# A change to a kernel

A Trainium2 kernel in raw Bass. Each change is traced through the code before it is run; then its result is given, and at the end why.

## The inputs

From the reference program:

~~~python
D_MODEL = 1024
BATCH = 1
SEQ = 1024
DEPTH = 1
CHUNK = 64
N_META = 16
HEAD_DIM = 64
SB_HEADS = 8
SWA_HEADS = 8
SWA_KV_HEADS = 2
SWA_GROUP = SWA_HEADS // SWA_KV_HEADS
SB_WIDTH = SB_HEADS * HEAD_DIM
SWA_WIDTH = SWA_HEADS * HEAD_DIM
SWA_KV_WIDTH = SWA_KV_HEADS * HEAD_DIM
MIX_WIDTH = SB_WIDTH + SWA_WIDTH
IN_WIDTH = 3 * SB_WIDTH + SWA_WIDTH + 2 * SWA_KV_WIDTH
IN_SPLITS = (SB_WIDTH, 2 * SB_WIDTH, 3 * SB_WIDTH, 3 * SB_WIDTH + SWA_WIDTH,
             3 * SB_WIDTH + SWA_WIDTH + SWA_KV_WIDTH)
SB_BLOCK = 128
WINDOW = 128
WINDOW_CHUNKS = WINDOW // CHUNK
ROPE_THETA = 10000.0
PEER_HEADS = 8
PEER_N_KEYS = 128
PEER_N_EXPERTS = PEER_N_KEYS * PEER_N_KEYS
PEER_KEY_DIM = 128
PEER_HALF = PEER_KEY_DIM // 2
PEER_TOPK = 16
PEER_TOKEN_BLOCK = 128
RMS_EPS = 1e-6
kernel_name = 'hybrid_stickbreak_swa_sink_peer_block'
_drawn_inputs = setup_inputs
def setup_inputs(seed: int = 0) -> dict:
    key = jax.random.key(seed)
    ks = jax.random.split(key, 16)
    f32 = jnp.float32
    nrm = lambda k, shape, s: jax.random.normal(k, shape, f32) * s
    return {
        'x': nrm(ks[0], (BATCH, SEQ, D_MODEL), 1.0),
        'meta_tokens': nrm(ks[1], (N_META, D_MODEL), 1.0),
        'ln_mix': 1.0 + nrm(ks[2], (DEPTH, D_MODEL), 0.02),
        'w_in': nrm(ks[3], (DEPTH, D_MODEL, IN_WIDTH), D_MODEL ** -0.5),
        'sb_out_norm': 1.0 + nrm(ks[4], (DEPTH, SB_WIDTH), 0.02),
        'swa_out_norm': 1.0 + nrm(ks[5], (DEPTH, SWA_WIDTH), 0.02),
        'sinks': nrm(ks[6], (DEPTH, SWA_HEADS), 0.5),
        'w_out': nrm(ks[7], (DEPTH, MIX_WIDTH, D_MODEL), MIX_WIDTH ** -0.5),
        'ln_ffn': 1.0 + nrm(ks[8], (DEPTH, D_MODEL), 0.02),
        'peer_query': nrm(ks[9], (DEPTH, D_MODEL, PEER_HEADS * PEER_KEY_DIM), D_MODEL ** -0.5),
        'peer_sub_keys': nrm(ks[10], (DEPTH, PEER_HEADS, 2, PEER_N_KEYS, PEER_HALF), PEER_HALF ** -0.5),
        'expert_u': nrm(ks[11], (DEPTH, PEER_N_EXPERTS, D_MODEL), D_MODEL ** -0.5),
        'expert_v': nrm(ks[12], (DEPTH, PEER_N_EXPERTS, D_MODEL), 0.1),
        'final_norm': 1.0 + nrm(ks[13], (D_MODEL,), 0.02),
    }
def setup_inputs(seed=0):
    import zlib
    import numpy as np
    out = dict(_drawn_inputs(seed))
    spreads = {}
    factors = {'sb_out_norm': 17.387,
     'swa_out_norm': 16.875,
     'sinks': 8.0,
     'ln_ffn': 30.244,
     'final_norm': 7.559}
    for name, (base, spread) in spreads.items():
        noise = np.random.default_rng([zlib.crc32(name.encode()), seed]).standard_normal(out[name].shape)
        drawn = base * np.exp(spread * noise) if base else spread * noise
        out[name] = __import__('jax').numpy.asarray(drawn.astype(out[name].dtype))
    for name, factor in factors.items():
        out[name] = (out[name] * factor).astype(out[name].dtype)
    return out
~~~

## The kernel

This version passes the check below. Parts that the changes do not touch are left out, as marked.

~~~python
from contextlib import ExitStack
import numpy as np
import concourse.bass as bass
# ... lines 4 to 9 stand in the diff
P = 128
D = 1024
SEQ = 1024
META = 16
HD = 64
HEADS = 8
PAIRS = HEADS // 2
DC = D // P
NT = SEQ // P
# ... lines 19 to 26 left out
QSCALE = HD ** -0.5
NKEYS = 128
NEXP = NKEYS * NKEYS
TOPK = 16
PH = 8
K = PH * TOPK
NEG = -1e30
NB = 9
GRP = 2
NG = K // GRP
HALF = P // GRP
# ... lines 38 to 43 left out
NC = _at
# ... lines 45 to 48 left out
GW = 2 * P
# ... lines 50 to 87 left out
QA, KA, QB, VA, KV = range(5)
# ... lines 89 to 118 left out
PARTS = [((0, 1), (1, 2), (2, 4), (4, 6), (6, 8))] + [((0, 4), (4, 8))] * (NT - 1)
def part_number(t, i):
    return sum(len(parts) for parts in PARTS[:t]) + i + 1
ONE_MORE, NARROW, WIDE = 43, 56, STREAM_BLOCKS * NG
RING = [8, 7, 0, 4, 5, 6, 2, 3]
SLOT, BEFORE, _free = [], [], list(RING)
# ... lines 125 to 133 left out
    BEFORE.append(max((at for at in range(max(0, _G - NB), _G) if SLOT[at] == SLOT[_G]), default=None))
VISIT = [SLOT[:G + 1].count(slot) for G, slot in enumerate(SLOT)]
TILES = [0, 1, NT] + list(range(2, NT))
NA = 16
CUT = (NKEYS - NA) * NKEYS
DENSE = (4, 5, 6)
# ... lines 140 to 164 stand in the diff
    return sum(x not in DENSE for x in range(t))
GAINS = []
# ... lines 167 to 177 left out
C_WM = C_IOTA + NC
# ... lines 179 to 187 left out
    def link(self, instruction):
        self.n += 1
        instruction.then_inc(self.semaphore, 1)
        self.engine.wait_ge(self.semaphore, self.n)
# ... lines 192 to 196 left out
def block_program(nc, x, meta, w_chunks, w_v, consts, rope_cs, w_out, sinks, w_query, keys_t, experts, dense_u, counts, out):
    with ExitStack() as ctx:
        def sb(name, words):
            return ctx.enter_context(nc.sbuf_tensor(name, [P, words], F32))
        def sem(name):
            return ctx.enter_context(nc.semaphore(name))
        def scratch(name, shape):
            return nc.dram_tensor(name, shape, F32, kind="Internal").ap()
        def parts(region, sizes):
            at, views = 0, []
            for words in sizes:
                views.append(region[:, at:at + words])
                at += words
            return views
        def grid(view, a):
            return view.rearrange("p (a n) -> p a n", a=a)
        ps = ctx.enter_context(nc.psum_tensor("ps", [P, 8, 512], F32))
        cst = sb("cst", C_ALL)
        ident = cst[:, C_ID:C_ID + P]
# ... lines 216 to 224 left out
        ident64 = cst[:, C_ID64:C_ID64 + HALF]
        stage_v = sb("stage", D)
        oa_v = sb("oa", 2 * PAIRS * P)
        keysT_v = sb("keysT", PH * NKEYS)
        keysT = grid(keysT_v, PH)
        r_uv = sb("r_uv", NB * 2 * D)
        uv = grid(r_uv[:, :], NB)
# ... lines 232 to 241 left out
        r_wo = sb("r_wo", DC * D)
        wout = grid(r_wo[:, :], DC)
        r_wq = sb("r_wq", DC * D)
        wq = grid(r_wq[:, :], DC)
        wv = r_wq[:, 0:DC * VW].rearrange("p (c i n) -> p c i n", c=DC, i=PAIRS)
        stream_chunk_v = sb("stream_chunk", D)
# ... lines 248 to 257 left out
        gid_v = sb("gid", 2 * P)
        gid = [grid(view, GRP) for view in (gid_v[:, 0:P], gid_v[:, P:2 * P], cst[:, C_WM:C_WM + P])]
# ... lines 260 to 270 left out
        half = TOPK // 2 * NC
# ... lines 272 to 290 left out
        gates, gn3 = (g0, g1), grid(gn, PH)
# ... lines 292 to 303 left out
        nssq, nr = actv[:, 0:NT + 1], actv[:, NT + 1:2 * NT + 2]
        facc = ssb_v[:, 2 * 512:4 * 512].rearrange("p (u h n) -> p u h n", u=2, h=2)
        q_first, (k_first_v,) = grid(hnn, PAIRS), parts(r_wk[:, TOP_AT:], [PAIRS * (GW + META)])
# ... lines 307 to 328 stand in the diff
        def chunk_home(c):
            return wchunk[CHUNK_HOME[c]]
# ... lines 331 to 386 left out
        hnT_done, hnT_kept, qT_done, qT_kept, key_done, key_kept = (
            sem("hnT_done"), sem("hnT_kept"), sem("qT_done"), sem("qT_kept"), sem("key_done"),
            sem("key_kept"))
        gate_in, gate_exp, routed = sem("gate_in"), sem("gate_exp"), sem("routed")
        rows_in = [sem(f"rows_in{i}") for i in range(NB)]
        idx_ready, dotted, diag_ready, rows_used = (
            sem("idx_ready"), sem("dotted"), sem("diag_ready"), sem("rows_used"))
        hs_in = sem("hs_in")
        routes_ready, routes_out, hn_out, part_out = sem("routes_ready"), sem("routes_out"), sem("hn_out"), sem("part_out")
# ... lines 396 to 404 stand in the diff
            sem("h2_copied"), sem("h2_free"), sem("h3_ready"), sem("h3_squared"), sem("out_ready"),
            sem("out_done"))
# ... lines 407 to 415 left out
        def _(sp_eng):
            e = sp_eng
            def load_x(n):
                rows = x[n * P:n * P + P, :] if n < NT else meta
                e.dma_start(xt_of[n][0:rows.shape[0], :], rows).then_inc(x_in[n], 16)
# ... lines 421 to 437 left out
            e.dma_start(grid(r_wq[:, 0:DC * VW], DC), w_v).then_inc(wv_in, 16)
# ... lines 439 to 514 left out
            def store_routes(t):
                i = dense_of(t)
                e.wait_ge(routes_ready, i + 1)
                e.dma_start(route_dram[i, :, 0, :], idxf).then_inc(routes_out, 16)
                e.dma_start(route_dram[i, :, 1, :], gn).then_inc(routes_out, 16)
            def load_routes(i):
                e.dma_start(table_of[i][:, 0:2, :], route_dram[i]).then_inc(table_in, 16)
            def load_dense(n):
                if n >= DB:
                    if n - DB < NA:
                        e.wait_ge(dots_done, n - DB + 1)
                    else:
                        e.wait_ge(dense_used, n - DB - NA + 1)
                a = n % NA
                if n < NA:
                    e.dma_start(dense[n % DB].rearrange("p (c k) -> p c k", c=DC), dense_u[a]).then_inc(chunk_in[n % DB], 16)
                else:
                    e.dma_start(dense[n % DB], experts[CUT + P * a:CUT + P * a + P, D:2 * D]).then_inc(chunk_in[n % DB], 16)
# ... lines 533 to 604 left out
            for b in range(NT):
# ... lines 606 to 620 left out
                elif b + 2 < NT:
                    gate(e, "sp", mix_done, 4 * b + 8)
                    load_window(b + 2)
# ... lines 624 to 641 stand in the diff
                load_dense(n)
            e.wait_ge(idx_ready, part_number(NT - 1, 1))
            e.wait_ge(part_out, 16 * (ND - 1))
            for i in range(ND - 1):
# ... lines 646 to 657 left out
        def _(pool):
# ... lines 659 to 688 left out
            def gathers_of(b, late=None):
                for k in range(K):
# ... lines 691 to 705 left out
                    if b in DENSE:
                        g.indirect_dma_start(uv[:, SLOT[G], :], None, experts,
                                             bass.IndirectOffsetOnAxis(idx[b % 2][:, k:k + 1], 0),
                                             bounds_check=CUT - 1, oob_is_err=False
                                             ).then_inc(rows_in[SLOT[G]], 16)
                    else:
                        g.indirect_dma_start(uv[:, SLOT[G], :], None, experts,
                                             bass.IndirectOffsetOnAxis(idx[b % 2][:, k:k + 1], 0)
                                             ).then_inc(rows_in[SLOT[G]], 16)
# ... lines 715 to 721 left out
        def _(act):
# ... lines 723 to 743 left out
            def keep_values(k):
# ... lines 745 to 753 left out
                else:
                    a.activation(vall[0:rows, n, 0:512], ps[0:rows, 7, :], ACT.Copy)
                    own_values = (vown[:, :], vall[:, 1, 512:VW])[k]
                    a.activation(own_values, ps[0:rows, 6, 0:P], ACT.Copy).then_inc(v_kept, 1)
            for k in range(5):
                square_rows(k)
            def keep_piece(i):
                m, p, tb, c = PIECES[i]
                scale = QSCALE if m in (QA, QB) else 1.0
# ... lines 763 to 785 left out
            def bank(u, r, c0, r0=0):
# ... lines 787 to 811 left out
            def late_weights(b, first, u):
# ... lines 813 to 817 left out
                a.activation(lw[u % 2][0:r, :, c0:GW], bank(u, r, c0), ACT.Exp).then_inc(lw_ready, 1)
            def tile_step(step, t):
# ... lines 820 to 831 left out
                elif step == "ob":
                    act.wait_ge(ob_done, t + 1)
                    a.activation(sq[:, 4:8, :], grid(ps[:, 6, :], 4), ACT.Square)
                    a.activation(ob[:, :, :], grid(ps[:, 6, :], 4), ACT.Copy).then_inc(ob_kept, 1)
# ... lines 836 to 862 left out
                elif step == "q0":
                    act.wait_ge(qT_done, 1)
                    a.activation(qT[:, 0, :], ps[:, 7, 0:P], ACT.Copy).then_inc(q0_kept, 1)
                elif step == "key0":
                    act.wait_ge(key0_read, 1)
                    a.activation(s_all[:, 0, :], ps[:, 1, 0:P], ACT.Copy)
                    a.activation(s_all[:, PH, :], ps[:, 7, 0:P], ACT.Copy).then_inc(key0_kept, 1)
                elif step[0] == "qT":
                    i = step[1]
                    act.wait_ge(qT_done, PH * t + 4 * i + 4)
# ... lines 873 to 881 left out
                elif step[0] == "gexp":
                    h0, h1 = PARTS[t][step[1]]
                    act.wait_ge(gate_in, part_number(t, step[1]))
                    a.activation(gn[:, TOPK * h0:TOPK * h1], gn[:, TOPK * h0:TOPK * h1], ACT.Exp).then_inc(gate_exp, 1)
            at0 = {9: ["exp", ("V", 0)], 10: ["pT"], 11: [("V", 1)], 13: [("V", 2)], 14: ["ob"], 16: ["ob_r2"], 19: ["oa", "r2"],
                   20: ["h2sq"], 22: ["hnT"], 23: ["q0", "key0"], 24: [("gexp", 0)]}
            for s in range(NS + 1):
# ... lines 889 to 910 left out
                if FIRST_AT <= s < FIRST_AT + DC:
# ... lines 912 to 915 left out
                    last = a.activation(wout[:, c, :], wout[:, c, :], ACT.Copy, scale=mixgain[:, c:c + 1])
                    if c in (7, 1, 3):
                        last.then_inc(wout_scaled, 1)
            at = {5: "exp", 8: "pT", 10: "ob", 11: "oa", 13: "r2", 16: "h2sq", 19: "hnT", 24: ("qT", 0),
                  26: ("keys", 0), 28: ("qT", 1), 30: ("keys", 1), 50: ("gexp", 0)}
# ... lines 921 to 944 stand in the diff
                    act.wait_ge(close_added, i + 1)
                    link(a.activation(qT_v[:, :], closing[i], ACT.Square, accum_out=rs[:, 2 * i:2 * i + 1]))
                    rsqrt_of(rs[:, 2 * i + 1:2 * i + 2], rs[:, 2 * i:2 * i + 1], D).then_inc(close_squared, 1)
            def finish(b):
# ... lines 949 to 952 left out
                link(a.activation(qT_v[:, :], rows, ACT.Square, accum_out=r4[:, 0:1]))
                if b < NT - 1:
                    log_exp_table()
                rsqrt_of(r4[:, 1:2], r4[:, 0:1], D).then_inc(h3_squared, 1)
            def experts_of(b, more, late=None):
# ... lines 958 to 981 stand in the diff
                        log_exp_table()
                        for u in late_units(late, n - WEIGHTS[late]):
# ... lines 984 to 991 left out
        def _(dve):
# ... lines 993 to 1044 left out
            def bank(u, r, c0, r0=0):
# ... lines 1046 to 1124 left out
            def tile_step(step, t):
                if step == "rope":
                    k0 = META if t else 0
# ... lines 1128 to 1162 left out
                elif step == "ob_add":
# ... lines 1164 to 1168 left out
                    for i, bank in ((0, 6), (1, 0)):
                        v.scalar_tensor_tensor(out=hg[:, i, :], in0=ps[:, bank, :], scalar=r2[:, 1:2], in1=hg[:, i, :],
                                               op0=ALU.mult, op1=ALU.add).then_inc(ob_added, 1)
# ... lines 1172 to 1185 left out
                elif step == "h2":
# ... lines 1187 to 1191 left out
                    v.scalar_tensor_tensor(out=hg, in0=ps[:, 4:6, :], scalar=r2[:, 1:2], in1=hg,
                                           op0=ALU.mult, op1=ALU.add).then_inc(h2_ready, 1)
# ... lines 1194 to 1202 left out
                elif step[0] in ("scores", "numbers"):
                    h0, h1 = PARTS[t][step[1]]
                    heads, second = slice(h0, h1), slice(PH + h0, PH + h1)
# ... lines 1206 to 1209 left out
                elif step[0] == "gate":
                    h0, h1 = PARTS[t][step[1]]
# ... lines 1212 to 1215 left out
                    if (t, step[1]) == (0, 0):
                        look_up(0, 1, 1, eq_ssb)
                        spread(idx[0], idxf, TOPK // 2, TOPK).then_inc(idx_ready, 1)
                    else:
                        spread(idx[t % 2], idxf, TOPK * h0, TOPK * h1).then_inc(idx_ready, 1)
                elif step[0] == "routed":
                    h0, h1 = PARTS[t][step[1]]
                    heads = slice(h0, h1)
                    dve.wait_ge(gate_exp, part_number(t, step[1]))
# ... lines 1225 to 1228 left out
                    if t in DENSE:
# ... lines 1230 to 1234 left out
                        spread(gates[t % 2], gn_kept, TOPK * h0, TOPK * h1).then_inc(routed, 1)
                    else:
                        spread(gates[t % 2], gn, TOPK * h0, TOPK * h1).then_inc(routed, 1)
# ... lines 1238 to 1241 left out
                elif step[0] == "open":
# ... lines 1243 to 1250 left out
                    heads, second = slice(0, 1), slice(PH, PH + 1)
# ... lines 1252 to 1256 left out
                    spread(idx[0], idxf, 0, TOPK // 2).then_inc(idx_half, 1)
# ... lines 1258 to 1261 left out
                elif step[0] == "look":
                    h = step[1]
                    if h == 0 and t - 1 in DENSE:
                        dve.wait_ge(routes_out, 32 * dense_of(t - 1) + 32)
# ... lines 1266 to 1271 left out
            at_first = {1: "rope", 5: "mask", 7: "norm", 12: "pT", 18: "r2", 19: "h2", 21: "hn", 35: ("scores", 0),
                        36: ("numbers", 0), 49: ("gate", 0), 52: ("routed", 0)}
            for h in range(4):
                at.update({(27, 28, 30, 31)[h]: ("top", h), 36 + 4 * h: ("pick", h)})
                at_first.update({(30, 31, 33, 34)[h]: ("top", h), 37 + 3 * h: ("best", h), 38 + 3 * h: ("look", h)})
# ... lines 1277 to 1282 stand in the diff
                         13: [("top", 4)], 14: [("routed", 2), ("top", 5)], 15: [("scores", 3), ("numbers", 3)],
                         16: [("best", 4), ("best", 5)], 17: [("look", 4)], 18: [("look", 5)],
                         20: [("gate", 3), ("top", 6)], 22: [("top", 7)],
                         23: [("scores", 4), ("numbers", 4)], 24: [("routed", 3)], 25: [("best", 6), ("best", 7)],
                         26: [("look", 6)], 27: [("look", 7)], 28: [("gate", 4)], 32: [("routed", 4)]}
# ... lines 1288 to 1309 left out
            def add_rows(b):
                dve.wait_ge(rows_used, K * b + K + NB)
                hg = grid(hs if b == NT - 1 else h2cur[:, :], 2)
                v.tensor_tensor(hg, ps[:, 0:2, :], hg, ALU.add).then_inc(h3_ready, 1)
            def finish(b):
# ... lines 1315 to 1319 left out
                for h in range(2 if b == NT - 1 else 1):
                    part = slice(h, h + 1) if b == NT - 1 else slice(0, 2)
                    v.scalar_tensor_tensor(out=hg[:, part, :], in0=hg[:, part, :], scalar=r4[:, 1:2],
                                           in1=ps[:, g0 + part.start:g0 + part.stop, :], op0=ALU.mult, op1=ALU.mult
# ... lines 1324 to 1363 stand in the diff
                    dve.wait_ge(part_in, 16 * (ND - 1))
                hg = grid(closing[i], 2)
                v.tensor_tensor(hg, ps[:, 2 + 2 * i:4 + 2 * i, :], hg, ALU.add).then_inc(close_added, 1)
            def close_scale(i):
# ... lines 1368 to 1371 left out
                v.scalar_tensor_tensor(out=hg, in0=hg, scalar=rs[:, 2 * i + 1:2 * i + 2], in1=ps[:, 2:4, :], op0=ALU.mult,
                                       op1=ALU.mult).then_inc(close_ready, 1)
            def gated_ident(m):
                b, n = m // NG, m % NG
                for i, (h0, h1) in enumerate(PARTS[b]):
                    if n == TOPK // GRP * h0:
                        dve.wait_ge(routed, part_number(b, i))
                if m >= 3:
                    dve.wait_ge(diag_ready, GRP * (m - 2))
                v.tensor_tensor(gid[m % 3][:, :, :], ident64.unsqueeze(1).to_broadcast([P, GRP, HALF]),
                                gates[b % 2][:, GRP * n:GRP * n + GRP].unsqueeze(2).to_broadcast([P, GRP, HALF]),
                                ALU.mult).then_inc(gid_ready, 1)
            def experts_of(b, more, late=None):
                if b:
                    dve.wait_ge(dotted, K * b)
# ... lines 1387 to 1390 left out
                for n in range(NG + 1):
                    if n < NG:
                        for k in range(GRP * n, GRP * n + GRP):
                            slot = SLOT[K * b + k]
                            dve.wait_ge(rows_in[slot], 16 * VISIT[K * b + k])
                            if b in DENSE and k >= 2:
                                dve.wait_ge(dotted, K * b + k - 1)
# ... lines 1398 to 1404 stand in the diff
                    if n == 3 and b and b - 1 not in DENSE:
                        finish(b - 1)
# ... lines 1407 to 1424 stand in the diff
                        if n == CLOSE_SCALE_AT:
                            for i in range(ND):
# ... lines 1427 to 1432 left out
                    if late is not None:
                        for u in late_units(late, n - SOFT):
                            late_softplus(b, late, u)
                        for i in range(LATE[late][1][-1][0] + 1):
                            if n == LATE_AT[late][last_of(late, i)] + WEIGHTS[late] + 2:
# ... lines 1438 to 1444 stand in the diff
                experts_of(b, b < NT - 1, LATE_OF[b] if b < len(LATE_OF) else None)
            add_rows(NT - 1)
            finish(NT - 1)
        @block.tensor
        def _(pe):
            t_ = nc.tensor
# ... lines 1451 to 1517 left out
            def bank(u, r, c0, c1=GW, r0=0):
# ... lines 1519 to 1539 left out
            def first_scores(u, h, opens):
# ... lines 1541 to 1551 left out
                k0 = P * j if j < NT else GW
# ... lines 1553 to 1586 left out
            def late_scores(b, first, u, h):
# ... lines 1588 to 1593 left out
                if h == 0:
# ... lines 1595 to 1600 left out
                    each = loads_of(first, m)
# ... lines 1602 to 1623 left out
                at = 2 * P + P * (j % 2)
                unit_weigh(ps[:, 6, GW * (i % 2):GW * (i % 2) + GW], c0, r, lkv[load_with(first, u) % LKB][:, at:at + P], lw[u % 2],
                           j == 2 * g + 1, j == NT)
# ... lines 1627 to 1633 stand in the diff
                    if a_ >= 2:
                        pe.wait_ge(dots_kept, a_ - 1)
                w = dense[a_ % DB].rearrange("p (c k) -> p c k", c=DC)
                for c in range(4 * half, 4 * half + 4):
                    last = t_.matmul(ps[:, DOT_BANKS[a_ % 2], 0:DT], w[:, c, :], late_hnT[:, c, :], start=c == 0, stop=c == DC - 1)
                if half:
                    last.then_inc(dots_done, 1)
            def turn_tables():
                pe.wait_ge(key_kept, 4 * NT)
# ... lines 1643 to 1679 stand in the diff
                    last = t_.matmul(ps[:, 2 + 2 * j + i, :], late_act[:, a_, P * j:P * j + P],
                                     dense[n % DB][:, 512 * i:512 * i + 512], start=a_ == 0, stop=a_ == NA - 1)
                if i == 1:
                    last.then_inc(dense_used, 1)
            def spread_gain(at, first=4):
                for c in range(DC):
                    last = t_.matmul(ps[:, first + c // 4, P * (c % 4):P * (c % 4) + P], cst[:, at + c:at + c + 1].to_broadcast([P, P]),
                                     ident, start=True, stop=True)
                last.then_inc(gain_spread, 1)
            def tile_step(step, t):
# ... lines 1690 to 1693 left out
                elif step == "turn":
                    k0 = META if t else 0
# ... lines 1696 to 1700 left out
                    else:
                        pe.wait_ge(routed, part_number(t - 1, 0))
# ... lines 1703 to 1707 left out
                    t_.matmul(ps[:, 6, :], perm, qb_v, start=True, stop=True).then_inc(turn_done, 1)
# ... lines 1709 to 1784 left out
                elif step[0] == "query":
# ... lines 1786 to 1795 left out
                    if c1 == DC:
                        last.then_inc(qT_done, 1)
# ... lines 1798 to 1858 left out
            def experts_of(b, more, late=None):
                for n in range(NG):
# ... lines 1861 to 1867 left out
                    pe.wait_ge(diag_ready, K * b + GRP * n + GRP)
# ... lines 1869 to 1885 left out
                    if late is not None:
                        for u in late_units(late, n - LATER):
                            late_later(b, late, u)
                        for u in late_units(late, n - WEIGHTS[late] - 1):
# ... lines 1890 to 1904 stand in the diff
            for b in range(NT):
                experts_of(b, b < NT - 1, LATE_OF[b] if b < len(LATE_OF) else None)
# ... lines 1907 to 1924 left out
def rope_table():
    f = np.float32
    half = HD // 2
# ... lines 1928 to 1959 left out
        ("counts", np.tile(np.concatenate([np.arange(NKEYS), CUT + NKEYS * np.arange(NA)]).astype(np.float32), (P, 1))),
# ... lines 1961 to 1970 left out
~~~

## The check

Each version is built for the chip and then run in the instruction-level simulator with its race detector on. The run must end, and the outputs must be finite and agree with the reference within bounds. A version can fail by a data race, a semaphore race, a deadlock, NaN or inf, wrong values, a read of memory that it has not written, or a refusal by the build. The simulator fills memory that was never written with NaN and refuses most reads of bytes that still belong to an earlier tile. The race detector takes semaphore waits and drains, with what follows from them, as order. Queue order serves between TensorE's matmuls and transposes, except in the row-tile case below; on another engine it does not order a compute instruction's write after an earlier compute instruction's read, whatever the distance. It also counts as data races, when nothing orders them, two engines on one PSUM bank and 32-partition quadrant, reads included; two matmuls from different row tiles of one tiling mode into one bank and quadrant; and two Pool instructions in which different Q7 cores both read or both write the same 16 partitions, the cores being counted from each operand's start partition. A wait on an engine's compute instruction covers its earlier compute instructions. Most reads of SBUF or PSUM bytes last written under another tensor's name are refused, padding included.

## Change 1, to the kernel above

~~~diff
--- before.py
+++ after.py
@@ -4,6 +4,7 @@
 from concourse import mybir
 F32 = mybir.dt.float32
 U32 = mybir.dt.uint32
+BF16 = mybir.dt.bfloat16
 ALU = mybir.AluOpType
 ACT = mybir.ActivationFunctionType
 AX = mybir.AxisListType
@@ -140,25 +141,22 @@
 ND = len(DENSE)
 DT = ND * P
 DB = 4
-UNIT = 8
-NU_OF = P // UNIT
-CHUNK_U = 512 // (NA * UNIT)
+UNIT = 16
+UNITS = P // UNIT
+SPLIT = 3
 DOT_BANKS = (4, 5)
-ACT_BANKS, DVE_BANKS = (6, 3), (7, 2)
-STEP = 4
-SHARE = 16
-DOTS_AT = 30
-TABLE_SPLIT_AT, TABLE_TURN_AT, TABLE_KEEP_AT = (56, 58, 60), 62, 63
-ACT_STEPS_AT = {h: h for h in range(P // STEP)}
-DVE_UNITS_AT = {u: u for u in range(2 * NU_OF)}
-ACT_COUNTS_AT = {h + 1: h for h in range(P // STEP)}
-ACT_SHARES_AT = {4 * j: j for j in range(P // SHARE)}
-DVE_COUNTS_AT = {u + 1: u for u in range(2 * NU_OF)}
-COUNTED = CHUNK_U * UNIT
-ACT_TIMES_AT = {COUNTED // STEP * (m + 1) + 1: m for m in range(P // COUNTED)}
-DVE_TIMES_AT = {CHUNK_U * m + CHUNK_U + 1: m for m in range(2 * NU_OF // CHUNK_U)}
-SUMS_AT = [35 + 13 * v // 16 for v in range(2 * NA)]
-CLOSE_ADD_AT, CLOSE_SQUARE_AT, CLOSE_SCALE_AT = 61, 62, 63
+TURN_BANKS = (6, 7, 3)
+UNIT_BANKS = (6, 2, 4)
+GATED = 4
+DOT_AT = {NG * (NT - 2) + 31 + h * 16 // 13: h for h in range(26)}
+DOT_AT.update({NG * (NT - 1) + h - 26: h for h in range(26, 2 * NA)})
+KEEP_AT = {n + 1: h // 2 for n, h in DOT_AT.items() if h % 2}
+TABLE_SPLIT_AT, TABLE_TURN_AT, TABLE_KEEP_AT, PARTS_AT = (56, 58, 60), 62, 63, (1, 2, 3)
+UNIT_AT = {2 + u * 4 // 3: u for u in range(ND * UNITS)}
+COUNT_AT = {n + 1: u for n, u in UNIT_AT.items()}
+TIMES_AT = {n + 3: u for n, u in UNIT_AT.items()}
+SUMS_AT = [36 + 23 * v // 32 for v in range(2 * NA)]
+CLOSE_ADD_AT, CLOSE_SQUARE_AT, CLOSE_SCALE_AT = 60, 61, 62
 def dense_of(t):
     return DENSE.index(t)
 def finished_before(t):
@@ -307,22 +305,24 @@
         k_first = grid(k_first_v, PAIRS)
         stage = [stage_v[:, GW * u:GW * u + GW] for u in range(STB)]
         kb_first = r_wk[:, TOP_AT + 2 * 256 + 2 * PH * NC + 512 + 2 * K:TOP_AT + 2 * 256 + 2 * PH * NC + 512 + 4 * K]
-        late_act_v, turned_v, counts_v, numbers_v, table0_v = parts(
-            r_wo[:, :], [NA * DT, 3 * ND * P, P + NA, P, 3 * P])
-        late_act = grid(late_act_v, NA)
-        turned_of = [grid(turned_v[:, 3 * P * i:3 * P * i + 3 * P], 3) for i in range(ND)]
-        key_iota, block_iota = counts_v[:, 0:P], counts_v[:, P:P + NA]
-        numbers = numbers_v.bitcast(U32)
-        late_hnT_v, dense_v, table1_v, table2_v = parts(r_wq[:, :], [DC * DT, DB * D, 3 * P, 3 * P])
+        late_hnT_v, dense_v, table0_v, table1_v, numbers_v = parts(r_wo[:, :], [DC * DT, DB * D, 3 * P, 3 * P, P])
         late_hnT = grid(late_hnT_v, DC)
         dense = [dense_v[:, D * u:D * u + D] for u in range(DB)]
+        numbers = numbers_v.bitcast(U32)
+        late_act_v, table2_v, turned_v, counts_v, rest0, rest1 = parts(r_wq[:, :], [NA * DT, 3 * P, ND * P, P + NA, P, P])
+        late_act = grid(late_act_v, NA)
+        key_iota, block_iota = counts_v[:, 0:P], counts_v[:, P:P + NA]
         table_of = [grid(view, 3) for view in (table0_v, table1_v, table2_v)]
-        marks = [view.rearrange("p (k n) -> p k n", k=UNIT) for view in
-                 (stage_v[:, :], stream_chunk_v[:, :], oa_v[:, :], keysT_v[:, :])]
-        act_marks, dve_marks = marks[0:2], marks[2:4]
-        dve_shares = [in_v[:, UNIT * NA * u:UNIT * NA * u + UNIT * NA].rearrange("p (k n) -> p k n", k=UNIT) for u in range(2)]
-        act_shares = [in_v[:, 256 + SHARE * NA * u:256 + SHARE * NA * u + SHARE * NA].rearrange("p (k n) -> p k n", k=SHARE)
-                      for u in range(2)]
+        turned_of = [grid(turned_v[:, P * i:P * i + P].bitcast(BF16), 2) for i in range(ND)]
+        gate_parts_v, sums_v = parts(keysT_v[:, :], [ND * SPLIT * P // 2, UNIT * NA])
+        gate_parts = [grid(gate_parts_v[:, SPLIT * P // 2 * i:SPLIT * P // 2 * (i + 1)].bitcast(BF16), SPLIT) for i in range(ND)]
+        sums_of = grid(sums_v, NA)
+        marks = [view.bitcast(BF16).rearrange("p (n k) -> p n k", k=UNIT) for view in (stage_v[:, :], stream_chunk_v[:, :])]
+        key_counts = oa_v[:, :].bitcast(BF16).rearrange("p (n k) -> p n k", k=UNIT)
+        same_v, share0_v, share1_v, block_counts_v = parts(
+            in_v, [NA * UNIT // 2, SPLIT * NA * UNIT // 2, SPLIT * NA * UNIT // 2, NA * UNIT // 2])
+        same, block_counts = grid(same_v.bitcast(BF16), NA), grid(block_counts_v.bitcast(BF16), NA)
+        shares = [view.bitcast(BF16).rearrange("p (s a k) -> p s a k", s=SPLIT, k=UNIT) for view in (share0_v, share1_v)]
         spent = (stage_v[:, :], stream_chunk_v[:, :])
         gn_kept = tops_v
         closing = [pT_v[:, 0:D], pT_v[:, D:2 * D], h2cur[:, :]]
@@ -396,9 +396,7 @@
         late_in, table_in, part_in = sem("late_in"), sem("table_in"), sem("part_in")
         dots_done, dots_kept, dense_used = sem("dots_done"), sem("dots_kept"), sem("dense_used")
         tables_split, tables_turned, tables_kept = sem("tables_split"), sem("tables_turned"), sem("tables_kept")
-        act_marked, act_shared, dve_marked, act_counted, dve_counted, act_timed, dve_timed = (
-            sem("act_marked"), sem("act_shared"), sem("dve_marked"), sem("act_counted"), sem("dve_counted"), sem("act_timed"),
-            sem("dve_timed"))
+        marked, counted, timed = sem("marked"), sem("counted"), sem("timed")
         close_added, close_squared, close_ready = sem("close_added"), sem("close_squared"), sem("close_ready")
         gid_ready = sem("gid_ready")
         h2_copied, h2_free, h3_ready, h3_squared, out_ready, out_done = (
@@ -624,18 +622,18 @@
                     store_routes(b)
                     store_columns(b + 1)
             e.wait_ge(mix_done, 4 * NT)
-            e.dma_start(counts_v, counts).then_inc(late_in, 16)
-            e.wait_ge(routes_out, 32 * (ND - 1))
-            load_routes(0)
-            e.wait_ge(qT_done, PH * NT)
             e.wait_ge(hn_out, 16 * ND)
             for i in range(ND):
                 e.dma_start(late_hnT[:, :, P * i:P * i + P], hn_dram[i].rearrange("p (c n) -> p c n", c=DC)
                             ).then_inc(late_in, 16)
             for n in range(DB):
                 load_dense(n)
+            e.wait_ge(routes_out, 32 * (ND - 1))
+            load_routes(0)
+            load_routes(1)
             store_routes(NT - 2)
-            load_routes(1)
+            e.wait_ge(qT_done, PH * NT)
+            e.dma_start(counts_v, counts).then_inc(table_in, 16)
             e.wait_ge(routes_out, 32 * ND)
             load_routes(2)
             for n in range(DB, NA + DB):
@@ -921,24 +919,15 @@
             at_first = {6: "exp", 12: "pT", 14: "ob", 15: "oa", 17: "r2", 20: "h2sq", 23: "hnT", 26: ("qT", 0),
                         28: ("keys", 0), 29: ("qT", 1), 30: ("keys", 1), 50: ("gexp", 0)}
             own_first, own_at = {5: ("gexp", 1), 13: ("gexp", 2), 21: ("gexp", 3), 31: ("gexp", 4)}, {23: ("gexp", 1)}
+            own_late = {20: ("gexp", 1)}
             def keep_dots(i):
                 act.wait_ge(dots_done, i + 1)
                 a.activation(late_act[:, i, :], ps[:, DOT_BANKS[i % 2], 0:DT], ACT.Gelu).then_inc(dots_kept, 1)
             def keep_tables():
                 for i in range(ND):
                     act.wait_ge(tables_turned, i + 1)
-                    a.activation(turned_of[i], grid(ps[:, (6, 7, 3)[i], 0:3 * P], 3), ACT.Copy).then_inc(tables_kept, 1)
-            def mark_step(h):
-                at = STEP * h
-                mark = act_marks[h // 2 % 2][:, STEP * (h % 2):STEP * (h % 2) + STEP, :]
-                if h == 0:
-                    act.wait_ge(late_in, 16 + 16 * ND)
-                if h >= 4:
-                    act.wait_ge(act_counted, h - 3)
-                for k in range(STEP):
-                    last = a.activation(mark[:, k, :], key_iota, ACT.Square, scale=-1.0, bias=turned_of[0][:, 1, at + k:at + k + 1])
-                link(last)
-                a.activation(mark, mark, ACT.Relu, scale=-2.0, bias=1.0).then_inc(act_marked, 1)
+                    a.activation(turned_of[i], grid(ps[:, TURN_BANKS[i], 0:2 * P], 2), ACT.Copy)
+                    a.activation(gate_parts[i][:, 0, :], ps[:, TURN_BANKS[i], 2 * P:3 * P], ACT.Copy).then_inc(tables_kept, 1)
             def close_square():
                 log_exp_table()
                 for i in range(ND):
@@ -958,24 +947,31 @@
                 for n in range(NG):
                     act.wait_ge(dotted, K * b + GRP * (n + 1))
                     link(a.activation(actv[:, GRP * n:GRP * n + GRP], actv[:, GRP * n:GRP * n + GRP], ACT.Gelu))
-                    act.wait_ge(gid_ready, NG * b + n + 1)
+                    if b < GATED:
+                        act.wait_ge(gid_ready, NG * b + n + 1)
+                    else:
+                        for i, (h0, h1) in enumerate(PARTS[b]):
+                            if n == TOPK // GRP * h0:
+                                act.wait_ge(routed, part_number(b, i))
+                        for k in range(GRP * n, GRP * n + GRP):
+                            last = a.activation(actv[:, k:k + 1], actv[:, k:k + 1], ACT.Copy, scale=gates[b % 2][:, k:k + 1])
+                        link(last)
                     for k in range(GRP * n, GRP * n + GRP):
-                        a.activation(uv[:, SLOT[K * b + k], 0:HALF], gid[(NG * b + n) % 3][:, k % GRP, :], ACT.Copy,
-                                     scale=actv[:, k:k + 1]).then_inc(diag_ready, 1)
+                        a.activation(uv[:, SLOT[K * b + k], 0:HALF], gid[(NG * b + n) % 3][:, k % GRP, :] if b < GATED else ident64,
+                                     ACT.Copy, scale=actv[:, k:k + 1]).then_inc(diag_ready, 1)
                     if NG * b + n - 1 in STREAM_AT:
                         keep_piece(STREAM_AT[NG * b + n - 1])
                     if n == 1 and b and b - 1 not in DENSE:
                         finish(b - 1)
                     if more and n in (at if b else at_first):
                         tile_step((at if b else at_first)[n], b + 1)
-                    if n in (own_at if b else own_first):
-                        tile_step((own_at if b else own_first)[n], b)
-                    if b == NT - 2 and DOTS_AT <= n - 1 and (n - 1 - DOTS_AT) % 2 and (n - 1 - DOTS_AT) // 2 < NA:
-                        keep_dots((n - 1 - DOTS_AT) // 2)
+                    mine = own_first if b == 0 else own_at if b < GATED else own_late
+                    if n in mine:
+                        tile_step(mine[n], b)
+                    if NG * b + n in KEEP_AT:
+                        keep_dots(KEEP_AT[NG * b + n])
                     if b == NT - 2 and n == TABLE_KEEP_AT:
                         keep_tables()
-                    if b == NT - 1 and n in ACT_STEPS_AT:
-                        mark_step(ACT_STEPS_AT[n])
                     if b == NT - 1 and n == CLOSE_SQUARE_AT:
                         close_square()
                     if late is not None and (late_units(late, n - WEIGHTS[late]) or late_units(late, n - LOGS)):
@@ -1277,6 +1273,9 @@
             at_own = {1: [("top", 4)], 5: [("top", 5)], 7: [("top", 6)], 10: [("top", 7)], 11: [("scores", 1)],
                       12: [("numbers", 1)], 13: [("pick", 4)], 16: [("pick", 5)], 18: [("pick", 6)], 20: [("pick", 7)],
                       21: [("gate", 1)], 25: [("routed", 1)]}
+            at_early = {50: [("top", 4)], 53: [("top", 5)], 55: [("top", 6)], 58: [("top", 7)],
+                        60: [("scores", 1), ("numbers", 1)], 62: [("pick", 4)]}
+            own_late = {1: [("pick", 5)], 10: [("pick", 6)], 12: [("pick", 7)], 18: [("gate", 1)], 22: [("routed", 1)]}
             own_first = {0: [("top", 1)], 2: [("scores", 1), ("numbers", 1), ("best", 1)], 3: [("look", 1)],
                          4: [("gate", 1), ("top", 2)], 6: [("top", 3), ("routed", 1)], 7: [("scores", 2), ("numbers", 2)],
                          8: [("best", 2), ("best", 3)], 9: [("look", 2)], 10: [("look", 3)], 11: [("gate", 2)],
@@ -1324,40 +1323,47 @@
                                            ).then_inc(out_ready, 1)
             def split_table(i):
                 rows, second = table_of[i][:, 0, :], table_of[i][:, 2, :]
-                dve.wait_ge(table_in, 16 * ND)
+                dve.wait_ge(table_in, 16 * (ND + 1))
                 link(v.tensor_copy(numbers, rows))
                 link(v.tensor_scalar(numbers, numbers, NKEYS - 1, None, ALU.bitwise_and))
                 link(v.tensor_copy(second, numbers))
                 v.tensor_tensor(rows, rows, second, ALU.subtract).then_inc(tables_split, 1)
+            def split_gates(i):
+                dve.wait_ge(tables_kept, i + 1)
+                link(v.tensor_tensor(rest0, ps[:, TURN_BANKS[i], 2 * P:3 * P], gate_parts[i][:, 0, :], ALU.subtract))
+                link(v.tensor_copy(gate_parts[i][:, 1, :], rest0))
+                link(v.tensor_tensor(rest1, rest0, gate_parts[i][:, 1, :], ALU.subtract))
+                link(v.tensor_copy(gate_parts[i][:, 2, :], rest1))
+            def widen_counts():
+                v.tensor_copy(key_counts, key_iota.unsqueeze(2).to_broadcast([P, P, UNIT]))
+                link(v.tensor_copy(block_counts, block_iota.unsqueeze(2).to_broadcast([P, NA, UNIT])))
             def mark_unit(u):
-                mark, share = dve_marks[u % 2], dve_shares[u % 2]
-                i, k0 = 1 + u // NU_OF, UNIT * (u % NU_OF)
+                mark, share, i = marks[u % 2], shares[u % 2], u // UNITS
+                first, second = (turned_of[i][:, m, UNIT * (u % UNITS):UNIT * (u % UNITS) + UNIT] for m in range(2))
+                gate_of = gate_parts[i][:, :, UNIT * (u % UNITS):UNIT * (u % UNITS) + UNIT]
+                if u >= 2:
+                    dve.wait_ge(counted, u - 1)
+                if u >= 1:
+                    dve.wait_ge(marked, u)
+                v.tensor_tensor(mark, key_counts, second.unsqueeze(1).to_broadcast([P, P, UNIT]), ALU.is_equal)
+                link(v.tensor_tensor(same, block_counts, first.unsqueeze(1).to_broadcast([P, NA, UNIT]), ALU.is_equal))
+                v.tensor_tensor(share, same.unsqueeze(1).to_broadcast([P, SPLIT, NA, UNIT]),
+                                gate_of.unsqueeze(2).to_broadcast([P, SPLIT, NA, UNIT]), ALU.mult).then_inc(marked, 1)
+            def times_gates(u):
+                at, bank = P * (u // UNITS) + UNIT * (u % UNITS), UNIT_BANKS[u % 3]
                 if u == 0:
-                    dve.wait_ge(tables_kept, ND)
-                    dve.wait_ge(late_in, 16 + 16 * ND)
-                if u >= 2:
-                    dve.wait_ge(dve_counted, u - 1)
-                v.tensor_tensor(mark, key_iota.unsqueeze(1).to_broadcast([P, UNIT, P]),
-                                turned_of[i][:, 1, k0:k0 + UNIT].unsqueeze(2).to_broadcast([P, UNIT, P]), ALU.is_equal)
-                link(v.tensor_tensor(share, block_iota.unsqueeze(1).to_broadcast([P, UNIT, NA]),
-                                     turned_of[i][:, 0, k0:k0 + UNIT].unsqueeze(2).to_broadcast([P, UNIT, NA]), ALU.is_equal))
-                v.tensor_tensor(share, share, turned_of[i][:, 2, k0:k0 + UNIT].unsqueeze(2).to_broadcast([P, UNIT, NA]), ALU.mult
-                                ).then_inc(dve_marked, 1)
-            def share_gates(j):
-                share, k0 = act_shares[j % 2], SHARE * j
-                if j == 0:
-                    dve.wait_ge(tables_kept, 1)
-                    dve.wait_ge(late_in, 16 + 16 * ND)
-                if j >= 2:
-                    dve.wait_ge(act_counted, SHARE // STEP * (j - 1))
-                link(v.tensor_tensor(share, block_iota.unsqueeze(1).to_broadcast([P, SHARE, NA]),
-                                     turned_of[0][:, 0, k0:k0 + SHARE].unsqueeze(2).to_broadcast([P, SHARE, NA]), ALU.is_equal))
-                v.tensor_tensor(share, share, turned_of[0][:, 2, k0:k0 + SHARE].unsqueeze(2).to_broadcast([P, SHARE, NA]), ALU.mult
-                                ).then_inc(act_shared, 1)
-            def times_counts(m, at, bank, timed):
-                dve.wait_ge(dots_kept, NA)
-                v.tensor_tensor(late_act[:, :, at:at + COUNTED], late_act[:, :, at:at + COUNTED],
-                                ps[:, bank, 0:COUNTED * NA].rearrange("p (k a) -> p a k", a=NA), ALU.mult).then_inc(timed, 1)
+                    dve.wait_ge(dots_kept, NA)
+                dve.wait_ge(counted, u + 1)
+                if u:
+                    dve.wait_ge(timed, u)
+                for half in range(2):
+                    k0 = UNIT // 2 * half
+                    last = v.tensor_reduce(
+                        sums_of[:, :, k0:k0 + UNIT // 2].rearrange("p a k -> p k a"),
+                        ps[:, bank + half, 0:UNIT // 2 * SPLIT * NA].rearrange("p (k s a) -> p k a s", s=SPLIT, a=NA), AX.X, ALU.add)
+                link(last)
+                v.tensor_tensor(late_act[:, :, at:at + UNIT], late_act[:, :, at:at + UNIT], sums_of[:, :, :], ALU.mult
+                                ).then_inc(timed, 1)
             def close_add(i):
                 dve.wait_ge(dense_used, NA)
                 if i < ND - 1:
@@ -1398,7 +1404,7 @@
                             v.tensor_tensor_reduce(spent[k % 2] if b in DENSE else uv[:, slot, 0:D], uv[:, slot, 0:D],
                                                    hnrep[:, k % GRP, :], 1.0, 0.0,
                                                    ALU.mult, ALU.add, actv[:, k:k + 1]).then_inc(dotted, 1)
-                        if NG * b + n + 1 < NG * NT:
+                        if NG * b + n + 1 < NG * GATED:
                             gated_ident(NG * b + n + 1)
                     if n == 0 and b:
                         add_rows(b - 1)
@@ -1407,18 +1413,14 @@
                     if b == NT - 2 and n in TABLE_SPLIT_AT:
                         split_table(TABLE_SPLIT_AT.index(n))
                     if b == NT - 1:
-                        if n in DVE_UNITS_AT:
-                            mark_unit(DVE_UNITS_AT[n])
-                        if n in ACT_SHARES_AT:
-                            share_gates(ACT_SHARES_AT[n])
-                        if n in DVE_TIMES_AT:
-                            m = DVE_TIMES_AT[n]
-                            dve.wait_ge(dve_counted, CHUNK_U * m + CHUNK_U)
-                            times_counts(m, P + COUNTED * m, DVE_BANKS[m % 2], dve_timed)
-                        if n in ACT_TIMES_AT:
-                            m = ACT_TIMES_AT[n]
-                            dve.wait_ge(act_counted, COUNTED // STEP * (m + 1))
-                            times_counts(m, COUNTED * m, ACT_BANKS[m % 2], act_timed)
+                        if n in PARTS_AT:
+                            split_gates(PARTS_AT.index(n))
+                        if n == PARTS_AT[0]:
+                            widen_counts()
+                        if n in UNIT_AT:
+                            mark_unit(UNIT_AT[n])
+                        if n in TIMES_AT:
+                            times_gates(TIMES_AT[n])
                         if n == CLOSE_ADD_AT:
                             for i in range(ND):
                                 close_add(i)
@@ -1438,7 +1440,10 @@
                                 late_out(b, late, i)
                     if more and n in (at if b else at_first):
                         tile_step((at if b else at_first)[n], b + 1)
-                    for step in (at_own if b else own_first).get(n, ()):
+                    if b + 1 >= GATED and more:
+                        for step in at_early.get(n, ()):
+                            tile_step(step, b + 1)
+                    for step in (own_first if b == 0 else at_own if b < GATED else own_late).get(n, ()):
                         tile_step(step, b)
             own.settle()
             for b in range(NT):
@@ -1627,7 +1632,7 @@
             def dense_dots(h):
                 a_, half = h // 2, h % 2
                 if h == 0:
-                    pe.wait_ge(late_in, 16 + 16 * ND)
+                    pe.wait_ge(late_in, 16 * ND)
                     pe.wait_ge(qT_kept, 2 * NT)
                 if half == 0:
                     pe.wait_ge(chunk_in[a_ % DB], 16 * (a_ // DB + 2))
@@ -1643,37 +1648,25 @@
                 for i in range(ND):
                     pe.wait_ge(tables_split, i + 1)
                     for place, which in ((0, 0), (1, 2), (2, 1)):
-                        last = t_.transpose(ps[:, (6, 7, 3)[i], P * place:P * place + P], table_of[i][:, which, :], ident)
+                        last = t_.transpose(ps[:, TURN_BANKS[i], P * place:P * place + P], table_of[i][:, which, :], ident)
                     last.then_inc(tables_turned, 1)
-            def count_tokens(bank, at, mark, share):
-                for k in range(mark.shape[1]):
-                    last = t_.matmul(ps[:, bank, NA * (at + k):NA * (at + k) + NA], mark[:, k, :], share[:, k, :],
+            def count_unit(u):
+                mark, share, bank = marks[u % 2], shares[u % 2], UNIT_BANKS[u % 3]
+                pe.wait_ge(marked, u + 1)
+                if u == 0:
+                    pe.wait_ge(dots_kept, NA)
+                if u >= 3:
+                    pe.wait_ge(timed, u - 2)
+                for k in range(UNIT):
+                    at = SPLIT * NA * (k % (UNIT // 2))
+                    last = t_.matmul(ps[:, bank + k // (UNIT // 2), at:at + SPLIT * NA], mark[:, :, k], share[:, :, :, k],
                                      start=True, stop=True)
-                return last
-            def count_dve(u):
-                m = u // CHUNK_U
-                if u == 0:
-                    pe.wait_ge(tables_kept, ND)
-                pe.wait_ge(dve_marked, u + 1)
-                if u % CHUNK_U == 0 and m >= 2:
-                    pe.wait_ge(dve_timed, m - 1)
-                count_tokens(DVE_BANKS[m % 2], UNIT * (u % CHUNK_U), dve_marks[u % 2], dve_shares[u % 2]).then_inc(dve_counted, 1)
-            def count_act(h):
-                m, each = h * STEP // COUNTED, SHARE // STEP
-                if h == 0:
-                    pe.wait_ge(tables_kept, ND)
-                pe.wait_ge(act_marked, h + 1)
-                pe.wait_ge(act_shared, h // each + 1)
-                if h * STEP % COUNTED == 0 and m >= 2:
-                    pe.wait_ge(act_timed, m - 1)
-                count_tokens(ACT_BANKS[m % 2], h * STEP % COUNTED, act_marks[h // 2 % 2][:, STEP * (h % 2):STEP * (h % 2) + STEP, :],
-                             act_shares[h // each % 2][:, STEP * (h % each):STEP * (h % each) + STEP, :]).then_inc(act_counted, 1)
+                last.then_inc(counted, 1)
             def dense_sums(v_):
                 a_, i = v_ // 2, v_ % 2
                 n = NA + a_
                 if v_ == 0:
-                    pe.wait_ge(act_timed, P // COUNTED)
-                    pe.wait_ge(dve_timed, 2 * P // COUNTED)
+                    pe.wait_ge(timed, ND * UNITS)
                 if i == 0:
                     pe.wait_ge(chunk_in[n % DB], 16 * (n // DB + 2))
                 for j in range(ND):
@@ -1890,15 +1883,13 @@
                             late_weigh(b, late, u)
                         for u in late_units(late, n):
                             late_scores(b, late, u, 1)
-                    if b == NT - 2 and DOTS_AT <= n < DOTS_AT + 2 * NA:
-                        dense_dots(n - DOTS_AT)
+                    if NG * b + n in DOT_AT:
+                        dense_dots(DOT_AT[NG * b + n])
                     if b == NT - 2 and n == TABLE_TURN_AT:
                         turn_tables()
                     if b == NT - 1:
-                        if n in ACT_COUNTS_AT:
-                            count_act(ACT_COUNTS_AT[n])
-                        if n in DVE_COUNTS_AT:
-                            count_dve(DVE_COUNTS_AT[n])
+                        if n in COUNT_AT:
+                            count_unit(COUNT_AT[n])
                         for v_ in range(2 * NA):
                             if SUMS_AT[v_] == n:
                                 dense_sums(v_)
~~~

### Trace

1. The diff in order.
 - Imports: `BF16` is added.
 - Constants: `UNIT = 16`, `UNITS = 8`, `SPLIT = 3`, `TURN_BANKS`, `UNIT_BANKS = (6, 2, 4)`, `GATED = 4`, and the new schedules `DOT_AT`, `KEEP_AT`, `UNIT_AT`, `COUNT_AT`, `TIMES_AT`, `SUMS_AT`.
 - Layout: `r_wo` now holds `late_hnT`, `dense`, tables 0 and 1 and `numbers`. `r_wq` holds `late_act`, table 2, `turned`, `counts` and the rests. bf16 views go over `stage_v`, `stream_chunk_v`, `oa_v`, `keysT_v` and `in_v`.
 - Semaphores: seven give way to `marked`, `counted`, `timed`.
 - SP: the late loads are reordered, and `counts` moves to `table_in`.
 - ACT: `mark_step` is removed, `keep_tables` splits its output, gates for b >= 4 are applied through `actv`, and dots are kept by `KEEP_AT`.
 - DVE: `split_gates`, `widen_counts`, `mark_unit`, `times_gates`, and new early and own steps.
 - PE: `count_unit` replaces the two counters, and dots go by `DOT_AT`.

2. Sizes. `r_wo` has 8 * 1024 = 8192 words; the parts are 3072 + 4096 + 384 + 384 + 128 = 8064. `r_wq`: 6144 + 384 + 384 + 144 + 128 + 128 = 7312. `keysT_v` has 1024 words: 3*3*64 = 576 plus 256 gives 832. `in_v` needs 128 + 384 + 384 + 128 = 1024. A mark needs 128*16 bf16 = 1024 words, the size of `stage_v`. All the sums whose regions are printed fit; the size of `in_v` is not printed.

3. Can bf16 hold the numbers? The second part is 0..127. The first is a multiple of 128 up to 127*128, a seven-bit significand, and `CUT + 128*a` is of the same kind. Both are exact, so `is_equal` compares true values. The gate goes in three bf16 pieces whose residues are formed in fp32, which keeps close to 24 bits.

4. Load counts. `late_in` now gets only three increments of 16, and `dense_dots` waits for `16 * ND` = 48. `table_in` gets three `load_routes` and one `counts` load, 64 in all, and `split_table` waits for `16 * (ND + 1)` = 64. Both waits ask for the full total, so a partial completion cannot meet them.

5. The dot schedule. NG = 64, NT = 8. For h = 0..25 the key is 384 + 31 + h*16//13: h = 0 at b = 6, n = 31; h = 12 at n = 31 + 14 = 45; h = 25 at n = 31 + 30 = 61. The update places h = 26..31 at 448..453, that is b = 7, n = 0, 1, 2, 3, 4, 5. So h = 29 is at n = 3, h = 30 at n = 4, h = 31 at n = 5. `last.then_inc(dots_done, 1)` fires only for the second half, so chunk a_ finishes at h = 2a_ + 1. After h = 29 `dots_done` is 15; it reaches 16 only with h = 31.

6. The keep schedule. `KEEP_AT` is n + 1 for odd h: keep 13 at 450, keep 14 at 452, keep 15 at 454 (b = 7, n = 6). `keep_dots(15)` begins with `act.wait_ge(dots_done, 16)`. Only its activation brings `dots_kept` to 16.

7. The unit schedule. `UNIT_AT = {2 + u * 4 // 3: u ...}` gives u = 0 at n = 2, u = 1 at 3, u = 2 at 4, u = 3 at 6, u = 12 at 18, u = 23 at 2 + 30 = 32. `COUNT_AT` adds one: u = 0 at n = 3, u = 12 at 19, u = 23 at 33. `TIMES_AT` adds three: u = 0 at n = 5, u = 23 at n = 35. Sums start at 36 and end at 36 + 22 = 58, before `CLOSE_ADD_AT` = 60.

8. Does the first count meet the dots in the right order on the PE queue? In the PE's `experts_of` at b = 7, n = 3, the printed order is `dense_dots(DOT_AT[NG * b + n])`, which is h = 29, then `count_unit(COUNT_AT[n])`, which is u = 0. `count_unit(0)` runs `pe.wait_ge(marked, 1)` and then, under `if u == 0`, `pe.wait_ge(dots_kept, NA)` with NA = 16. The only printed increment of `dots_kept` is in `keep_dots`, once for each of 16 chunks, so 16 requires `keep_dots(15)`. That waits for `dots_done` = 16, which requires the matmuls of `dense_dots(31)`. Those are two iterations later in the same PE stream, at n = 5, behind the wait. At this point at most 15 can be reached.

9. Could some other path supply the sixteenth increment? `DOT_AT` is keyed once per h, `dense_dots` is called only under `if NG * b + n in DOT_AT`, and the loop is `for n in range(NG)`, the same n for both calls. The PE wait sits in its instruction stream: a later matmul cannot pass it, since matmuls stay in program order on the TensorE. The cycle is PE wait (dots_kept 16) -> ACT keep 15 -> dots_done 16 -> PE h = 31 -> PE wait. No timing changes it.

10. Do the other engines stall too? ACT goes on to its waits on `dotted` and then stops at keep 15. The DVE has the same threshold in `times_gates(0)` at n = 5, `dve.wait_ge(dots_kept, NA)`. There the order would be harmless by itself, but ACT depends on the PE, so the DVE also stops. The expert gathers cannot help, as none increments `dots_done`.

11. Is anything met earlier? The moved PE work at b = 6 uses banks 4 and 5, and `dense_dots` waits for `dots_kept, a_ - 1` before reusing a bank: chunk 2 waits for 1, chunk 13 for 12, all kept by ACT from 385-range indices onward with no cycle. `turn_tables` at n = 62 uses 6, 7 and 3 and waits for `key_kept, 4 * NT`. `keep_tables` on ACT at n = 63 follows it.

12. Gating for b >= 4. `gated_ident` is built for m < 256, and ACT reads `gid` only while b < 4; index 255 is built at b = 3, n = 62, so the counts meet. ACT's own wait on `routed, part_number(b, i)` falls at n = 0 and n = 32. For part 1 the DVE issues `("routed", 1)` at n = 22 and its `("gexp", 1)` on ACT is at n = 20, after `("gate", 1)` at n = 18. The ACT wait at n = 32 therefore has its producer ahead. The PE still waits for `routed` of part 0 in "turn", whose increments are unchanged.

13. Remaining places. `times_gates` reads banks `bank` and `bank + 1` of (6,7), (2,3), (4,5), and `count_unit` waits for `timed, u - 2` at u >= 3, which separates reuse of a pair. Eight tokens take 8 * 48 = 384 columns, inside a 512-word bank. `split_gates(0)` at n = 1 reads bank 6 before unit 0 overwrites it, ordered through `marked` from later DVE work. `split_gates(2)` reads bank 3 at n = 3, while unit 1, which writes bank 3, waits for `marked` = 2 issued after it. Whether left-out code touches `in_v`, `oa_v` or `keysT_v` late is not printed.

14. Weighing. The layout, number formats and load counts hold on the printed lines. The cycle of steps 8 and 9 is certain on every schedule: the PE waits at b = 7, n = 3 for a sixteenth kept chunk whose second half it issues only at n = 5. The forecast is a deadlock, ahead of any possible race in the unprinted parts.

Verdict before the run: it deadlocks (chance of passing: 3 in 100).

### Result

The version deadlocked.

~~~text
DeadlockException: Deadlock detected!
simulate(): machine quiescent with 52 timeline(s) still parked — deadlock:
  core 0 I-10514: parked on SemWait { wait: SyncWait { sync_type: semaphore, id: 213, ant_name: Some("dotted"), wait_mode: sem_ge_imm, wait_value: Some(908), wait_reg: None }, receive_overhead_ns: 8 }
  core 0 I-17713: parked on SemWait { wait: SyncWait { sync_type: semaphore, id: 231, ant_name: Some("counted"), wait_mode: sem_ge_imm, wait_value: Some(1), wait_reg: None }, receive_overhead_ns: 11 }
[cut]
~~~

## Trying a fix

Steps 8 and 9 found the cycle. The printed waits are its followers: `counted` 1 belongs to `mark_unit(2)` on the DVE at n = 4, and `dotted` 908 to the ACT at n = 5. The PE's line is cut. `dense_dots(31)` must come by n = 3, its keep by 4.

~~~diff
--- before.py
+++ after.py
@@ -149,6 +149,6 @@
 UNIT_BANKS = (6, 2, 4)
 GATED = 4
-DOT_AT = {NG * (NT - 2) + 31 + h * 16 // 13: h for h in range(26)}
-DOT_AT.update({NG * (NT - 1) + h - 26: h for h in range(26, 2 * NA)})
+DOT_AT = {NG * (NT - 2) + 30 + h * 16 // 13: h for h in range(28)}
+DOT_AT.update({NG * (NT - 1) + h - 28: h for h in range(28, 2 * NA)})
 KEEP_AT = {n + 1: h // 2 for n, h in DOT_AT.items() if h % 2}
 TABLE_SPLIT_AT, TABLE_TURN_AT, TABLE_KEEP_AT, PARTS_AT = (56, 58, 60), 62, 63, (1, 2, 3)
~~~

Halves 0 to 27 fall at n = 30 to 63 of b = 6, and 28 to 31 at n = 0 to 3 of b = 7. The PE issues half 31 before `count_unit(0)`, and the ACT keeps chunk 15 at n = 4, needing `dotted` 906, which the DVE issues before `mark_unit(2)`. Starting at n = 30 matches the old `DOTS_AT`. The main risk is a second fault the deadlock hid: a race in the reused regions, or wrong values from the bf16 pieces. Chance of passing: 62 in 100.

The patched version passed the check.

The run confirms that the new `DOT_AT` alone removes the deadlock, though the patched version was not run on a chip. "The printed waits are its followers" says too little. The PE waits for `dots_kept` 16, ACT cannot reach keep 15 before `dotted` 908, and the DVE issues that only after its wait for `counted` 1, which comes from the PE behind its own wait. These three waits close a cycle too, so half 31 at n = 3 would not help with keep 15 at n = 5 or later. The patch cures the fault with no added wait. It gives up a little of the spread: two of the six halves planned for b = 7 move into b = 6. "must come by n = 3" holds only while `UNIT_AT` and the place of the PE's wait under `if u == 0` stay; moving the marks, the counts and `times_gates(0)` later is another place.

## Why change 1 failed

A wait for a count must stand behind every instruction of its own stream that the count needs, since a PE matmul cannot pass a wait earlier in its own stream. Before the change, `DOTS_AT` = 30 put the last half at n = 61 of b = 6, ahead of all counting in b = 7. The counts then used banks 6, 3, 7 and 2, not the dot banks, and the PE's counting code held no wait for `dots_kept`. A chip would hang too: the cycle is in the program's own waits, and the Trainium skill names unsatisfiable waits as a cause of hangs.

The trace in hindsight. The forecast was right, and steps 8 and 9 decided it. Step 10 is false on how the others stop. "then stops at keep 15": ACT stops at n = 5, before keep 15 at n = 6. It places the DVE stop at `times_gates(0)` at n = 5, but DVE stops at `mark_unit(2)` at n = 4. Its "There the order would be harmless by itself" is false too: keep 15 comes at n = 6 on ACT, behind a wait for `dotted` 910, which DVE issues only at n = 6, after `times_gates(0)` at n = 5 has waited for `dots_kept` 16. That is a further cycle, which the keep at n = 4 in the patched version also removes. Step 11's "385-range indices" is false: the first keep is at index 417. Step 13 left the late use of `in_v`, `oa_v` and `keysT_v` open, since it rests on left-out lines; the passing run with the same layout shows no such fault in the simulator.

To carry over. When work is rescheduled through per-iteration tables, compute the last iteration of each producer and the first of its consumer on the same engine. Include the hop through other engines, and check that no wait for a count precedes, in its own stream, an instruction that the count needs, directly or through another engine's waits.
